# A change to a kernel

A Trainium2 kernel in raw Bass. Each change is traced through the code before it is run; then its result is given, and at the end why.

## The inputs

From the reference program:

~~~python
D_MODEL = 1024
BATCH = 1
SEQ = 256
DEPTH = 2
GRID_W = 64
CTX_LEN = 256
N_MIXERS = 3
D_FF = 4 * D_MODEL
DEEPNORM_ALPHA = (2 * DEPTH) ** 0.25
DEEPNORM_BETA = (8 * DEPTH) ** -0.25
LN_EPS = 1e-5
RMS_EPS = 1e-6
GLA_HEADS = 4
GLA_DK = D_MODEL // 2
GLA_DV = D_MODEL
GLA_HK = GLA_DK // GLA_HEADS
GLA_HV = GLA_DV // GLA_HEADS
GLA_RANK = 16
GLA_GATE_NORM = 16.0
GLA_CHUNK = 64
GLA_IN = 2 * GLA_DK + 2 * GLA_DV + 2 * GLA_RANK
SSD_DI = 2 * D_MODEL
SSD_HEADDIM = 64
SSD_HEADS = SSD_DI // SSD_HEADDIM
SSD_GROUPS = 8
SSD_REP = SSD_HEADS // SSD_GROUPS
SSD_STATE = 128
SSD_CONV = 5
SSD_CHUNK = 64
SSD_GN = SSD_GROUPS * SSD_STATE
SSD_CONV_DIM = SSD_DI + 2 * SSD_GN
SSD_IN = SSD_DI + SSD_CONV_DIM + 2 * SSD_HEADS
HY_ORDER = 2
HY_SHORT = 3
HY_EMB = 33
HY_FW = 64
HY_DECAY_TARGET = 1e-2
HY_FAST_DECAY = 0.3
HY_SLOW_DECAY = 1.5
HY_FILTER_GAIN = 0.05
HEAD_DIM = 64
ROPE_BASE = 10000.0
EPS = 1e-6
NEG_INF = -1e30
Q_BLOCK = 128
NA_HEADS = 8
NA_WIN_R = 8
NA_WIN_C = 16
def setup_inputs(seed=0):
    out = dict(first_inputs(seed))
    for name, value in second_inputs(seed + 1).items():
        if name != "x":
            out[name + "_2"] = value
    return out
def setup_inputs(seed=0):
    import zlib
    import numpy as np
    out = dict(_drawn_inputs(seed))
    spreads = {}
    factors = {'gla_b_a2': 5.122,
     'gla_norm': 8.0,
     'ssd_conv_b': 8.0,
     'ssd_d': 8.0,
     'ssd_norm': 8.0,
     'na_rpb_2': 8.0,
     'na_q_g_2': 8.0,
     'na_k_g_2': 8.0,
     'mla_cq_g_2': 8.0,
     'mla_ckv_g_2': 6.794,
     'mla_q_g_2': 8.0,
     'mla_k_g_2': 8.0,
     'diff_q_g_2': 8.0,
     'diff_k_g_2': 8.0,
     'diff_lk1_2': 5.045,
     'diff_lq2_2': 8.0,
     'diff_lk2_2': 3.063,
     'diff_subln_g_2': 3.768}
    for name, (base, spread) in spreads.items():
        noise = np.random.default_rng([zlib.crc32(name.encode()), seed]).standard_normal(out[name].shape)
        drawn = base * np.exp(spread * noise) if base else spread * noise
        out[name] = __import__('jax').numpy.asarray(drawn.astype(out[name].dtype))
    for name, factor in factors.items():
        out[name] = (out[name] * factor).astype(out[name].dtype)
    return out
~~~

## The kernel

This version passes the check below. Parts that the changes do not touch are left out, as marked.

~~~python
import math
from contextlib import ExitStack
import concourse.bass as bass
from concourse import mybir
from concourse.alu_op_type import AluOpType as ALU
F32 = mybir.dt.float32
F32R = mybir.dt.float32r
U8 = mybir.dt.uint8
ACT = mybir.ActivationFunctionType
AX_X = mybir.AxisListType.X
P = 128
D = 1024
KD = D // P
NCTX = 256
NLAT = 256
T = NCTX + NLAT
TT = T // P
CTX, LAT, ALL = (0, NCTX), (NCTX, T), (0, T)
# ... lines 19 to 25 left out
GH, GDK, GDV = 4, 128, 256
# ... lines 27 to 29 left out
SH = SG * SREP
# ... lines 31 to 35 left out
NAH, MLH, DFH = 8, 8, 4
MQK, MNOPE, MROPE = 96, 64, 32
# ... lines 38 to 44 left out
FIRST = 3
# ... lines 46 to 48 left out
AM = 2 * SLOT // P
# ... lines 50 to 67 left out
        self.banks = []
# ... lines 69 to 75 left out
    def sem(self, name):
        if name not in self.sems:
            self.sems[name] = self.ctx.enter_context(self.nc.semaphore(name))
            self.total[name] = self.base[name] = 0
        return self.sems[name]
    def tick(self, name, by=1):
        sem = self.sem(name)
        self.total[name] += by * self.times
        return sem
    def nth(self, name, n):
        self.sem(name)
        return self.base[name] + n
    def all(self, name):
        self.sem(name)
        return self.total[name]
# ... lines 91 to 95 left out
        for n, (src, kt, w) in enumerate(sources):
# ... lines 97 to 119 left out
        _, kt, w, _ = self.slots[n]
        return self.wslots[:, n % RAW, 0:kt * w].rearrange("p (k w) -> p k w", k=kt)
    def part(self, buffer, n):
        _, kt, w, _ = self.slots[n]
        return buffer[:, (self.round_nth[n] - 1) % RING, 0:kt * w].rearrange("p (k w) -> p k w", k=kt)
    def stream(self, sp, phase, ahead=False):
        first, count, _, _ = self.phases[phase]
# ... lines 127 to 143 left out
    def round_weights(self, act, upto):
        upto = min(upto, len(self.slots) - 1)
        for n in range(self.next_split["act"], upto + 1):
            if self.slots[n][3]:
                if self.round_nth[n] > RING:
                    name, count = self.split_release[self.round_nth[n] - 1 - RING]
                    act.wait_ge(self.sem(name), count)
                act.wait_ge(*self.weights_in(n))
                act.activation(self.part(self.whi_r, n), self.slot(n), ACT.Copy)\
                    .then_inc(self.tick("weights_rounded"), 1)
        self.next_split["act"] = max(self.next_split["act"], upto + 1)
    def split_weights(self, engine, name, upto):
        upto = min(upto, len(self.slots) - 1)
        for n in range(self.next_split[name], upto + 1):
            if self.slots[n][3] == name:
                engine.wait_ge(self.sem("weights_rounded"), self.round_nth[n])
                engine.tensor_tensor(self.part(self.wlo_r, n), self.slot(n), self.part(self.whi, n), ALU.subtract)\
                    .then_inc(self.tick(f"weights_split_{name}"), 1)
        self.next_split[name] = max(self.next_split[name], upto + 1)
# ... lines 163 to 181 left out
        _, engine, nth = self.tiles[g]
# ... lines 183 to 205 left out
            pe.wait_ge(self.sem("input_split"), self.nth("input_split", k + 1))
# ... lines 207 to 215 left out
        s0, _, t0, _ = self.phases[phase]
# ... lines 217 to 219 left out
        s0, _, t0, _ = self.phases[phase]
# ... lines 221 to 228 left out
    def sb(self, stack, name, shape, dt=F32):
        self.names[name] = self.names.get(name, -1) + 1
        if self.names[name]:
            name += f"_{self.names[name]}"
        return stack.enter_context(self.nc.sbuf_tensor(name, shape, dt))
# ... lines 234 to 239 left out
        b.psum = ctx.enter_context(nc.psum_tensor("psum", [P, 8, 512], F32))
# ... lines 241 to 246 left out
        b.ident = b.sb(ctx, "ident", [P, P])
        b.snake = b.sb(ctx, "snake", [P, P])
        b.ones = b.sb(ctx, "ones", [P, P])
        b.half_ones = b.sb(ctx, "half_ones", [P, P])
        b.cols = b.sb(ctx, "cols", [P, 5, P])
        b.eps = b.sb(ctx, "eps", [P, 2])
# ... lines 253 to 273 left out
C_SILU, C_LNG, C_LNB, C_CONVB = (0, 0), (0, 32), (0, 64), (0, 96)
C_NORMG, C_SSDN, C_BADA2, C_GLAN, C_GLAB, C_CQG, C_CKVG, C_SUBLN = \
# ... lines 276 to 279 left out
def column(b, where, n, rows=P):
    t = where[0] + (where[1] + n) // P
    j = (where[1] + n) % P
    return b.cols[0:rows, t, j:j + 1]
# ... lines 284 to 329 left out
        gate = tiles(d["w_in_2"][l][:, a:a + D], KD)
# ... lines 331 to 352 left out
def ada_step(b, pe, phase, i, bank, own=False):
    s0, _, t0, _ = b.phases[phase]
# ... lines 355 to 362 left out
        ins = pe.matmul(b.psum[32 * q:32 * q + 32, bank, :], b.ada_c[:, blk, k, :],
                        b.slot(n)[:, 0, q % 2 * 512:(q % 2 + 1) * 512], start=k == 0, stop=k == KD - 1,
                        skip_group_check=True)
# ... lines 366 to 371 left out
    before = ADA_ROUND[phase] + r
# ... lines 373 to 379 left out
        ins = pe.transpose(b.psum[:, bank, t * P:(t + 1) * P], b.ada_flat[:, t * P:(t + 1) * P], b.ident[:])
# ... lines 381 to 388 left out
    bias = b.cols[:, where[0], where[1] + m0:where[1] + m0 + AM].rearrange("p (q t) -> p q t", q=4)
# ... lines 390 to 406 left out
    st = ExitStack()
# ... lines 408 to 429 left out
            def _(pool):
                pool.memset(b.ada_c[:], 0.0).then_inc(b.tick("stationary_cleared"), 1)
                pool.memset(rows[:], 0.0).then_inc(b.tick("rows_cleared"), 1)
                pool.memset(b.eps[:, 0:1], LN_EPS / ALPHA ** 2)
                pool.memset(b.eps[:, 1:2], RMS_EPS)
                b.split_weights(pool, "pool", b.phases["gla_a"][0] + RING - 1)
# ... lines 436 to 508 left out
            def _(dve):
                for n in range(2 * KD):
                    dve.wait_ge(b.sem("tile_turned"), b.nth("tile_turned", n + 1))
                    dve.tensor_copy(tokens[n], b.psum[:, 5 + n % 3, 0:2 * P]).then_inc(b.tick("tile_copied"), 1)
                dve.wait_ge(b.sem("columns_turned"), b.nth("columns_turned", 1))
                dve.tensor_copy(b.cols[:, 4, :], b.psum[:, 3, 0:P])
                dve.tensor_copy(b.cols[:, 0:4, :], b.psum[:, 2, :].rearrange("p (a b) -> p a b", a=4))\
                    .then_inc(b.tick("columns_copied"), 1)
                dve.wait_ge(b.sem("columns_copied"), b.nth("columns_copied", 1))
                dve.wait_ge(b.sem("vectors_turned"), b.nth("vectors_turned", 1))
                ada_finish(b, dve, 0, ada_turned(b, 4))
def input_parts(b, st, raw=None):
    b.UH = b.sb(st, "input_hi", [P, KD, T])
    b.UL = b.sb(st, "input_lo", [P, KD, T])
    b.UH_r, b.UL_r = b.UH[:].bitcast(F32R), b.UL[:].bitcast(F32R)
    if raw is not False:
        b.raw = b.sb(st, "input_raw", [P, 2, T]) if raw is None else raw
def raw_free(b, engine, k):
    if k >= 2:
        engine.wait_ge(b.sem("input_split"), b.nth("input_split", k - 1))
# ... lines 529 to 534 left out
        ins = dve.tensor_scalar(b.raw[:, k % 2, a:e], b.H1[:, k, a:e], b.mod1[:, l, sc + k, v:v + 1],
                                b.mod1[:, l, sh + k, v:v + 1], ALU.mult, ALU.add)
    ins.then_inc(b.tick("modulated"), 1)
def round_input(b, act, k, seg):
    act.wait_ge(b.sem("modulated"), b.nth("modulated", k + 1))
    act.activation(b.UH_r[:, k, seg[0]:seg[1]], b.raw[:, k % 2, seg[0]:seg[1]], ACT.Copy)\
        .then_inc(b.tick("input_rounded"), 1)
def split_input(b, dve, k, seg):
    dve.wait_ge(b.sem("input_rounded"), b.nth("input_rounded", k + 1))
    dve.tensor_tensor(b.UL_r[:, k, seg[0]:seg[1]], b.raw[:, k % 2, seg[0]:seg[1]], b.UH[:, k, seg[0]:seg[1]],
                      ALU.subtract).then_inc(b.tick("input_split"), 1)
def residual(b, dve, l, gate, seg, g, m, rate=None):
    b.split_weights(dve, "dve", b.last_slot(g) + AHEAD)
    dve.wait_ge(b.sem("product_done"), g + 1)
    src = b.bank(g)
    if rate is not None:
        src, (a, e) = rate[1], seg
        if m:
            dve.wait_ge(*b.evacuated(g - 1))
        dve.tensor_tensor(src[:, a:e], b.bank(g)[:, a:e], rate[0], ALU.mult).then_inc(b.tick("dve_step"), 1)
        dve.wait_ge(b.sem("dve_step"), b.all("dve_step"))
# ... lines 556 to 558 left out
        ins = dve.scalar_tensor_tensor(b.H1[:, m, a:e], src[:, a:e], b.mod1[:, l, gate * KD + m, v:v + 1],
                                       b.H1[:, m, a:e], ALU.mult, ALU.add)
    ins.then_inc(b.reads_out(g), 1)
class LayerSums:
    SHIFT, SUM, SQUARES = 4, 5, 6
    RING = 4
    def __init__(self, b, st, l, gate, seg, g0, late, rate=None, sq=None, acc=None):
        self.b, self.l, self.gate, self.seg, self.g0, self.late = b, l, gate, seg, g0, late
        self.n = seg[1] - seg[0]
        self.shift = b.sb(st, "ln_shift", [P, self.n])
        self.sq = b.sb(st, "ln_sq", [P, self.RING, self.n]) if sq is None else sq
# ... lines 570 to 576 left out
            engine.wait_ge(b.sem("centred"), b.nth("centred", m + 1))
# ... lines 578 to 592 left out
        pe.wait_ge(b.sem("squares_summed"), b.nth("squares_summed", KD - 2))
# ... lines 594 to 596 left out
        pe.wait_ge(b.sem("tile_squared"), b.nth("tile_squared", KD))
# ... lines 598 to 606 left out
            act.wait_ge(b.sem("squares_summed"), b.nth("squares_summed", max(m - self.RING, 1)))
        act.activation(self.sq[:, m % self.RING, :], self.tile(m), ACT.Square).then_inc(b.tick("tile_squared"), 1)
# ... lines 609 to 611 left out
            dve.tensor_tensor(self.tile(m), self.tile(m), self.shift[:], ALU.subtract).then_inc(b.tick("centred"), 1)
# ... lines 613 to 620 left out
                dve.wait_ge(b.sem("squares_summed"), b.nth("squares_summed", m - 1))
            dve.wait_ge(b.sem("tile_squared"), b.nth("tile_squared", m + 1))
# ... lines 623 to 629 left out
                dve.wait_ge(b.sem("centred"), b.nth("centred", m + 1))
# ... lines 631 to 643 left out
    act.activation(x, x, ACT.Identity, bias=column(b, C_LNB, w), scale=column(b, C_LNG, w)).then_inc(b.tick("layer_normed"), 1)
def layer_norm_stage(b, l, i, seg, dst, follow=None, room=None):
# ... lines 646 to 648 left out
    MEAN, SUM, SQUARES, RATE = 4, 5, 6, 7
    parts = [(v, x) for v, x in enumerate((LAT, CTX)) if seg == ALL or v == 0]
    w0 = (2 * l + i) * KD
    st = ExitStack()
    with st:
        stat = b.sb(st, "ln_stat", [P, 3, TT])
# ... lines 655 to 660 left out
        with b.stage() as block:
            @block.sync
            def _(sp):
                if follow:
                    b.load(sp, follow[2] + RING + RAW - 1)
            @block.tensor
            def _(pe):
                def spread(bank, row):
                    for t in range(nt):
                        ins = pe.matmul(b.psum[:, bank, t * P:(t + 1) * P], stat[:, row, t:t + 1].broadcast_to([P, P]), b.ident[:],
                                        start=t == 0, stop=t == nt - 1, skip_group_check=True)
                    return ins
                pe.wait_ge(b.sem("mean_ready"), b.nth("mean_ready", 1))
                spread(MEAN, 0).then_inc(b.tick("mean_spread"), 1)
                pe.wait_ge(b.sem("rates_ready"), b.nth("rates_ready", 1))
                spread(RATE, 2).then_inc(b.tick("rate_spread"), 1)
                if follow:
                    b.first_products(pe, follow[2], follow[3], follow[4])
            @block.scalar
            def _(act):
# ... lines 681 to 688 left out
                for k in range(KD):
                    act.wait_ge(b.sem("scaled"), b.nth("scaled", k + 1))
                    if follow:
                        raw_free(b, act, k)
                        for v, (c, d) in parts:
                            ins = act.activation(b.raw[:, k % 2, c:d], b.H1[:, k, c:d], ACT.Identity,
                                                 bias=gains[:, 1, k, v:v + 1], scale=gains[:, 0, k, v:v + 1])
                        ins.then_inc(b.tick("modulated"), 1)
                        round_input(b, act, k, seg)
                    else:
                        act.activation(dst[:, k, a:e], tile(k), ACT.Identity, bias=column(b, C_LNB, w0 + k),
                                       scale=column(b, C_LNG, w0 + k)).then_inc(b.tick("layer_normed"), 1)
            @block.vector
            def _(dve):
                def centre(k):
                    dve.tensor_tensor(tile(k), tile(k), b.psum[:, MEAN, 0:n], ALU.subtract).then_inc(b.tick("centred"), 1)
                def scale(k):
                    dve.wait_ge(b.sem("centred"), b.nth("centred", k + 1))
                    dve.tensor_tensor(tile(k), tile(k), b.psum[:, RATE, 0:n], ALU.mult).then_inc(b.tick("scaled"), 1)
# ... lines 708 to 710 left out
                dve.tensor_tensor(mm, mu, mu, ALU.mult).then_inc(b.tick("dve_step"), 1)
                dve.wait_ge(b.sem("dve_step"), b.all("dve_step"))
                dve.scalar_tensor_tensor(var, b.psum[:, SQUARES, 0:nt], 1.0 / D, mm, ALU.mult, ALU.subtract)\
                    .then_inc(b.tick("variance_ready"), 1)
                dve.wait_ge(b.sem("deviation_ready"), b.nth("deviation_ready", 1))
# ... lines 716 to 721 left out
                dve.wait_ge(b.sem("rate_spread"), b.nth("rate_spread", 1))
# ... lines 723 to 733 left out
            def _(pool):
                if follow:
                    sh, sc = (0, KD) if follow[1] == 0 else (3 * KD, 4 * KD)
                    pool.tensor_tensor(gains[:, 0], b.mod1[:, follow[0], sc:sc + KD, :], wide(C_LNG), ALU.mult)
                    pool.tensor_tensor(gains[:, 1], b.mod1[:, follow[0], sc:sc + KD, :], wide(C_LNB), ALU.mult)\
                        .then_inc(b.tick("gains_ready"), 1)
                    pool.wait_ge(b.sem("gains_ready"), b.nth("gains_ready", 1))
                    pool.tensor_tensor(gains[:, 1], gains[:, 1], b.mod1[:, follow[0], sh:sh + KD, :], ALU.add)\
                        .then_inc(b.tick("gains_ready"), 1)
                    b.split_weights(pool, "pool", follow[2] + RING - 1)
def finish_layer(b, l, seg, dst):
# ... lines 745 to 747 left out
    st = ExitStack()
    with st:
# ... lines 750 to 757 left out
        u0, _, t0, _ = b.phases[f"ffn{l}_up0"]
        sums = LayerSums(b, st, l, 5, seg, b.phases[f"ffn{l}_down1"][2], 2, sq=hid, acc=b.raw)
        layer_norm_stage(b, l, 0, seg, b.H1, (l, 1, u0, t0, [seg] * FIRST))
        with b.stage() as block:
# ... lines 762 to 764 left out
            def _(sp):
                if second:
                    for t in range(2):
                        sp.dma_start(tok[:, t], b.dram["ctx_2"][0][t * P:(t + 1) * P].rearrange("p (k f) -> p k f", f=P))\
                            .then_inc(b.tick("tokens_in", 16), 16)
                for i in range(2):
                    b.stream(sp, f"ffn{l}_up{i}")
                    b.stream(sp, f"ffn{l}_down{i}")
# ... lines 773 to 799 left out
            def _(act):
                def round_hidden(i, j):
                    act.wait_ge(b.sem("squared"), b.nth("squared", i * HT + j + 1))
                    act.activation(hid_hi_r[:, j, :], hid[:, j % NH, :], ACT.Copy).then_inc(b.tick("hidden_rounded"), 1)
                for i in range(2):
                    for j in range(HT):
# ... lines 806 to 810 left out
                        act.activation(hid[:, j % NH, :], b.bank(g)[:, a:e], ACT.Relu).then_inc(b.reads_out(g), 1)
# ... lines 812 to 830 left out
            def _(dve):
# ... lines 832 to 835 left out
                for i in range(2):
                    for j in range(HT):
# ... lines 838 to 840 left out
                        dve.tensor_tensor(hid[:, j % NH, :], hid[:, j % NH, :], hid[:, j % NH, :], ALU.mult)\
                            .then_inc(b.tick("squared"), 1)
# ... lines 843 to 852 left out
def gla_layer(b):
    st = ExitStack()
    with st:
        qk = b.sb(st, "gla_qk", [P, GH, 2, T])
        v = b.sb(st, "gla_v", [P, TT, D])
# ... lines 858 to 867 stand in the diff
    with st:
        input_parts(b, st)
        aT = b.sb(st, "gla_a", [2 * GRANK, T])
        wa = b.sb(st, "gla_wa", [2 * GRANK, 2, GH * GDK])
# ... lines 872 to 874 left out
        with b.stage() as block:
            a0, _, at, _ = b.phases["gla_a"]
            q0, _, qt, _ = b.phases["gla_qk"]
            v0, _, vt, _ = b.phases["gla_v"]
            g0, _, gt, _ = b.phases["gla_g"]
            @block.sync
            def _(sp):
                sp.wait_ge(b.sem("padded"), b.nth("padded", 1))
                for z in range(2):
                    sp.dma_start(wa[z * GRANK:(z + 1) * GRANK, z, :], d["gla_w_a2"][0, z])\
                        .then_inc(b.tick("gate_weights_in", 16), 16)
                b.stream(sp, "gla_a")
                for phase in ("gla_qk", "gla_v", "gla_g"):
                    b.stream(sp, phase)
            @block.gpsimd
            def _(pool):
                pool.memset(wa[:], 0.0).then_inc(b.tick("padded"), 1)
                pool.memset(reset[:], 1.0).then_inc(b.tick("reset_ready"), 1)
                pool.wait_ge(b.sem("reset_ready"), b.nth("reset_ready", 1))
                pool.memset(reset[:].rearrange("p (c r) -> p c r", r=P)[:, :, 0:1], 0.0).then_inc(b.tick("reset_ready"), 1)
                b.split_weights(pool, "pool", g0 + KD - 1)
# ... lines 896 to 918 left out
            def _(act):
# ... lines 920 to 923 left out
                act.activation(aT[:], b.bank(at)[P - 2 * GRANK:P, :], ACT.Copy).then_inc(b.reads_out(at), 1)
                def log_gate(n):
# ... lines 926 to 928 left out
                    act.activation(lx[:, n % 2, :], b.psum[:, 4 + n % 4, :], ACT.Identity,
                                         bias=column(b, C_GLAB, n)).then_inc(b.tick("logit_read"), 1)
                    act.wait_ge(b.sem("logit_read"), b.nth("logit_read", n + 1))
                    for f, kw in ((ACT.Abs, {}), (ACT.Exp, {"scale": -1.0}), (ACT.Ln, {"bias": 1.0})):
                        src = lx if f == ACT.Abs else le
# ... lines 934 to 936 left out
                        else:
                            ins.then_inc(b.tick("act_step"), 1)
                            act.wait_ge(b.sem("act_step"), b.all("act_step"))
# ... lines 940 to 957 left out
                for m in range(KD):
                    b.round_weights(act, b.last_slot(gt + m) + AHEAD)
                    act.wait_ge(b.sem("product_done"), gt + m + 1)
                    act.activation(gate[:, m, :], b.bank(gt + m), ACT.Silu).then_inc(b.reads_out(gt + m), 1)
            @block.vector
            def _(dve):
# ... lines 964 to 969 left out
                for n in range(2 * GH):
                    z, h = n // GH, n % GH
                    dve.wait_ge(b.sem("softplus_ready"), b.nth("softplus_ready", n + 1))
                    dve.scalar_tensor_tensor(le[:, n % 2, :], lx[:, n % 2, :], 0.0, le[:, n % 2, :],
                                                       ALU.min, ALU.subtract).then_inc(b.tick("dve_step"), 1)
                    dve.wait_ge(b.sem("dve_step"), b.all("dve_step"))
                    if z == 0:
                        ins = dve.tensor_tensor_scan(cum[:, 0, h, :], reset[:], le[:, n % 2, :], 0.0,
                                                     ALU.mult, ALU.add)
                    else:
# ... lines 980 to 986 stand in the diff
    NL = len(SIZES)
    NI = NL + 1
    CH = T // P
    ORDER = [(0, 1, 2, 3), (1, 0, 3, 2)]
    Q = GH * NL
    st = ExitStack()
    with st:
# ... lines 994 to 998 left out
        score = b.sb(st, "gla_score", [P, 2, TT, P])
        hd = b.sb(st, "gla_hd", [P, 2, T])
        khT = b.sb(st, "gla_khT", [P, 2, T])
        qhT = b.sb(st, "gla_qhT", [P, 2, 2, T])
# ... lines 1003 to 1008 stand in the diff
        STEPS = [1, 1, 1, 2, 2, 2, 1]
        HS = sum(STEPS)
# ... lines 1011 to 1025 left out
        with b.stage() as block:
            @block.sync
            def _(sp):
                sp.dma_start(wide_masks, d["c_gla_masks"].rearrange("p (z n k) -> p z n k", z=2, k=P))\
                    .then_inc(b.tick("masks_in", 16), 16)
                sp.dma_start(diag2[:], d["c_diag2"]).then_inc(b.tick("masks_in", 16), 16)
                b.stream(sp, "ada_core")
            @block.tensor
            def _(pe):
                def scores(h, it):
# ... lines 1036 to 1041 left out
                    for t in range(TT):
                        cols = slice(t * P, (t + 1) * P)
                        l, r = (ak[:, q % 2, cols], bq[:, q % 2, cols]) if it else (kT[:, h, cols], qT[:, h, cols])
                        ins = pe.matmul(b.psum[:, SCORE[m % 2], cols], l, r, start=t == 0, stop=t == TT - 1,
                                        skip_group_check=True)
# ... lines 1047 to 1057 left out
                def addends(h, i):
# ... lines 1059 to 1061 left out
                    for z in range(2):
                        c = ORDER[z][i]
                        pe.wait_ge(b.sem("key_hat_copied"), b.nth("key_hat_copied", 2 * h + z + 1))
                        ins = pe.matmul(b.psum[:, STATE[x % 2], z * GDV:(z + 1) * GDV], kh[:, z, c, :],
                                        v[:, c, h * GDV:(h + 1) * GDV], start=z == 0, stop=z == 1, skip_group_check=True)
                    ins.then_inc(b.tick("state_addend"), 1)
                def outputs(h):
                    pe.wait_ge(b.sem("score_taken"), b.nth("score_taken", (h + 1) * NI))
                    pe.wait_ge(b.sem("state_ready"), b.nth("state_ready", 2 * (h + 1) * (CH - 1)))
# ... lines 1071 to 1076 stand in the diff
                            pe.matmul(o[:, t * P:(t + 1) * P], v[:, t, h * GDV + vt * P:h * GDV + (vt + 1) * P],
                                      score[:, h % 2, t, :], start=t == 0, stop=False, skip_group_check=True)
                        for z in range(2):
                            for i in range(1, CH):
                                c = ORDER[z][i]
                                ins = pe.matmul(o[:, c * P:(c + 1) * P], state[:, z, i - 1, vt * P:(vt + 1) * P],
                                                qhT[:, h % 2, z, c * P:(c + 1) * P], start=False,
                                                stop=z == 1 and i == CH - 1, skip_group_check=True)
                        ins.then_inc(b.tick("output_made"), 1)
                EARLY = sum(STEPS[:2])
                for h in range(GH):
# ... lines 1088 to 1091 left out
                    for n in range(NL):
# ... lines 1093 to 1101 left out
                        if n == 2 and h:
                            outputs(h - 1)
                        if n in (3, 4):
# ... lines 1105 to 1110 stand in the diff
                addends(GH - 1, 2)
                ada_turn(b, pe, "ada_core", 4, TURNED)
                outputs(GH - 1)
            @block.scalar
            def _(act):
# ... lines 1116 to 1126 left out
                def hats(h):
# ... lines 1128 to 1132 left out
                    for z in range(2):
# ... lines 1134 to 1136 left out
                        act.activation(qhT[:, h % 2, z, :], cum[:, z, h, :], ACT.Exp, scale=INV)\
                            .then_inc(b.tick("hat_factors"), 1)
                def copy_keys(h, z):
# ... lines 1140 to 1142 left out
                    act.activation(kh[:, z, :, :].rearrange("p t k -> p (t k)"), b.psum[:, TURNED, :], ACT.Copy)\
                        .then_inc(b.tick("key_hat_copied"), 1)
                def copy_output(h):
                    for vt in range(2):
# ... lines 1147 to 1152 stand in the diff
                        act.wait_ge(b.sem("vectors_biased"), b.nth("vectors_biased", r))
                    act.activation(vec, ada_turned(b, TURNED), ACT.Copy).then_inc(b.tick("vectors_copied"), 1)
                factors(0)
                for h in range(GH):
                    for n in range(NL):
                        q = h * NL + n
                        if q + 1 < Q:
                            factors(q + 1)
                        if n == 2:
# ... lines 1162 to 1167 stand in the diff
                            copy_keys(h, n - 4)
                        if (h, n) in SUMS_OUT:
                            ada_copy(b, act, "ada_core", SUMS_OUT[h, n], ADA)
                copy_vectors(4)
                copy_output(GH - 1)
            @block.gpsimd
            def _(pool):
# ... lines 1175 to 1178 left out
                for h in range(GH):
                    for n in range(NL):
# ... lines 1181 to 1185 left out
                        pool.tensor_tensor(x, x, qT[:, h, :], ALU.mult).then_inc(b.tick("query_side"), 1)
# ... lines 1187 to 1195 left out
                        if n == 3:
                            for z in range(2):
                                pool.wait_ge(b.sem("hat_factors"), b.nth("hat_factors", 2 * h + z + 1))
                                x = qhT[:, h % 2, z, :]
                                pool.tensor_tensor(x, x, qT[:, h, :], ALU.mult).then_inc(b.tick("query_hat"), 1)
# ... lines 1201 to 1204 left out
            def _(dve):
# ... lines 1206 to 1226 left out
                def key_hats(h):
                    for z in range(2):
                        dve.wait_ge(b.sem("hat_factors"), b.nth("hat_factors", 2 * h + z + 1))
                        dve.tensor_tensor(khT[:, z, :], khT[:, z, :], kT[:, h, :], ALU.mult).then_inc(b.tick("key_hat"), 1)
# ... lines 1231 to 1247 left out
                for h in range(GH):
                    for n in range(NL):
# ... lines 1250 to 1256 left out
                        dve.tensor_tensor(x, x, kT[:, h, :], ALU.mult).then_inc(b.tick("key_side"), 1)
# ... lines 1258 to 1263 left out
                            states(h, 0)
                        if n in (0, 1) and h:
                            states(h - 1, n + 1)
# ... lines 1267 to 1301 stand in the diff
                b.product(pe, wt + FIRST, lambda x: x, pairs[0:3 * KD // 2], last=False, frees=False)
                sums.tensor_shift(pe)
                b.product(pe, wt + FIRST, lambda x: x, pairs[3 * KD // 2:], first=False)
                for j in range(FIRST + 1, KD):
                    b.products(pe, "gla_out", j, ALL, b.input(ALL))
# ... lines 1307 to 1324 stand in the diff
                        for j in range(FIRST):
                            sums.scalar(act, j)
                    elif m > FIRST:
                        sums.scalar(act, m - 1)
# ... lines 1329 to 1349 stand in the diff
    with st:
        xs = b.sb(st, "ssd_x", [P, TT, SDI])
        bt = b.sb(st, "ssd_b", [P, NCTX // P, SG * SN])
# ... lines 1353 to 1365 left out
def ssd_project(b, xs, bt, bT, cT, z, s, tok, dskip, rows, pick, unit, hide):
    d = b.dram
    R = 2 * SH
    dx, de, dt, dta, cum, wt, late, raw = (s[0:R, i // 4, (i % 4) * T:(i % 4 + 1) * T] for i in range(8))
# ... lines 1370 to 1374 left out
    st = ExitStack()
    with st:
# ... lines 1377 to 1380 left out
        d0, _, dtile, _ = b.phases["ssd_dt"]
        z0, _, zt, zn = b.phases["ssd_z"]
        layer_norm_stage(b, 0, 1, ALL, b.H1, (1, 0, d0, dtile, [ALL] + [LAT] * (FIRST - 1)), tri[:, 0])
        with b.stage() as block:
            x0, _, xt, xn = b.phases["ssd_xbc"]
            @block.sync
            def _(sp):
                sp.dma_start(dskip[:], d["ssd_d"][0:1, :].broadcast_to([P, SH]))\
                    .then_inc(b.tick("scan_constants_in", 16), 16)
                for phase in ("ssd_dt", "ssd_z", "ssd_xbc"):
                    b.stream(sp, phase)
# ... lines 1392 to 1414 left out
            def _(pool):
                b.split_weights(pool, "pool", x0 + xn - 1)
            @block.scalar
            def _(act):
                def step(*a, **k):
                    act.activation(*a, **k).then_inc(b.tick("act_step"), 1)
                    act.wait_ge(b.sem("act_step"), b.all("act_step"))
                b.round_weights(act, d0 + AHEAD)
                act.wait_ge(b.sem("product_done"), dtile + 1)
                act.activation(dx[:], b.bank(dtile)[P - R:P, :], ACT.Copy).then_inc(b.reads_out(dtile), 1)
                def softplus(part):
# ... lines 1426 to 1431 left out
                    else:
                        act.activation(de[:], de[:], ACT.Ln, bias=1.0).then_inc(b.tick("softplus_ready"), 1)
                for m in range(zn):
                    b.round_weights(act, b.last_slot(zt + m) + AHEAD)
                    act.wait_ge(b.sem("product_done"), zt + m + 1)
                    act.activation(z[:, m, :], b.bank(zt + m)[:, NCTX:T], ACT.Silu).then_inc(b.reads_out(zt + m), 1)
# ... lines 1438 to 1445 left out
                act.activation(unit_r, b.ident[:], ACT.Copy).then_inc(b.tick("picks_ready"), 1)
# ... lines 1447 to 1450 left out
                act.activation(wt[:, 0:NCTX], wt[:, 0:NCTX], ACT.Exp, scale=-1.0).then_inc(b.tick("decay_factors"), 1)
# ... lines 1452 to 1470 left out
            def _(dve):
                def step(ins):
                    ins.then_inc(b.tick("dve_step"), 1)
                    dve.wait_ge(b.sem("dve_step"), b.all("dve_step"))
                dve.tensor_tensor_scan(tri[:, 0, :], b.ones[:], b.ident[:], 0.0, ALU.mult, ALU.add)\
                    .then_inc(b.tick("dve_step"), 1)
                step(dve.tensor_tensor_scan(tri[:, 1, ::-1], b.ones[:], b.ident[:, ::-1], 0.0, ALU.mult, ALU.add))
                dve.tensor_scalar(hide_r, tri[:], 1.0, 1e30, ALU.subtract, ALU.mult).then_inc(b.tick("hide_ready"), 1)
# ... lines 1479 to 1488 left out
                dve.wait_ge(b.sem("dve_step"), b.all("dve_step"))
# ... lines 1490 to 1499 left out
                def conv_tile(m):
# ... lines 1501 to 1507 left out
                    src = b.bank(xt + m)[:, c0:T].rearrange("p (s t) -> p s t", s=segs)
# ... lines 1509 to 1532 left out
def ssd_core(b, xs, bt, bT, cT, y, s, tok, dskip, rows, pick, unit, hide):
# ... lines 1534 to 1539 left out
    psum = b.psum[:].rearrange("p b n -> p (b n)")
    def heads(ap):
        return ap.rearrange("p (h w) -> p h w", w=SHD)
    def spread(ap):
        return ap.unsqueeze(2).broadcast_to([P, SH, SHD])
    st = ExitStack()
    with st:
# ... lines 1547 to 1550 left out
        SEGS, SCORE, ADA = 3, 4, (3, 5)
# ... lines 1552 to 1561 left out
        with b.stage() as block:
            @block.sync
            def _(sp):
                b.stream(sp, "ada_scan")
            @block.tensor
            def _(pe):
# ... lines 1568 to 1579 left out
                for z in range(2):
                    for t in range(2):
# ... lines 1582 to 1585 left out
                        for g in range(SG):
                            ins = pe.matmul(late(i)[:, g // 2, HW * (g % 2):HW * (g % 2) + HW], cT[:, g, t * P:(t + 1) * P],
                                            s[:, z, g * HW:(g + 1) * HW], start=g % 2 == 0, stop=g % 2 == 1,
                                            skip_group_check=True)
# ... lines 1590 to 1599 left out
                def segment(g, r, z):
# ... lines 1601 to 1605 left out
                    pe.matmul(o, pick_r[:, h:h + 1].broadcast_to([P, P]), rows_r, start=True, stop=False,
                              skip_group_check=True)
                    pe.matmul(o.rearrange("p (a t) -> p a t", t=P)[:, 0:3:2, :], unit_r,
                              hide_r[:, z, :].unsqueeze(1).broadcast_to([P, 2, P]), start=False, stop=True,
                              skip_group_check=True).then_inc(b.tick("row_spread"), 1)
                def mix(g, r):
# ... lines 1612 to 1616 left out
                    for q in range(2):
                        for t in range(2):
                            a = (q if t == 0 else 1 - q) * P
                            ins = pe.matmul(b.psum[:, 6 + g % 2, q * HW + r * SHD:q * HW + (r + 1) * SHD],
                                            main(g)[:, r, t, a:a + P], xs[:, 2 + t, h * SHD:(h + 1) * SHD],
                                            start=r == 0 and q == 0 and t == 0, stop=r == SREP - 1 and q == 1 and t == 1,
                                            skip_group_check=True)
# ... lines 1624 to 1645 left out
            def _(act):
# ... lines 1647 to 1651 left out
                for h in range(SH // 2):
                    ins = act.activation(work[:, 3, h * SHD:(h + 1) * SHD], xs[:, 1, h * SHD:(h + 1) * SHD], ACT.Copy,
                                         scale=tok[:, 5, SH + h:SH + h + 1])
# ... lines 1655 to 1740 left out
    st = ExitStack()
    with st:
        sq = b.sb(st, "ssd_sq", [P, 2, NLAT])
# ... lines 1744 to 1753 left out
            def _(sp):
                b.stream(sp, "ssd_out")
# ... lines 1756 to 1759 left out
                        pe.wait_ge(b.sem("gated"), b.nth("gated", f - 2))
# ... lines 1761 to 1774 left out
                    pe.wait_ge(b.sem("squared"), b.nth("squared", f + 1))
# ... lines 1776 to 1794 left out
                    act.wait_ge(b.sem("gated"), b.nth("gated", f + 1))
# ... lines 1796 to 1798 left out
                        act.wait_ge(b.sem("square_added"), b.nth("square_added", f - 1))
                    act.activation(sq[:, f % 2, :], yT[:, f, :], ACT.Square).then_inc(b.tick("squared"), 1)
                b.round_weights(act, w0 + 2)
                act.wait_ge(b.sem("square_added"), b.nth("square_added", NF))
# ... lines 1803 to 1866 left out
            def _(sp):
                b.load(sp, n0 + RING + RAW - 1)
            @block.tensor
            def _(pe):
                for k in range(KD):
                    pe.wait_ge(b.sem("squared"), b.nth("squared", k + 1))
                    pe.matmul(b.psum[:, 4, :], b.ones[:], sq[:, k % 2, :], start=k == 0, stop=k == KD - 1)\
                        .then_inc(b.tick("square_added"), 1)
                b.first_products(pe, n0, g0, [cols] * FIRST)
# ... lines 1876 to 1905 left out
            def _(pool):
                b.split_weights(pool, "pool", n0 + RING - 1)
# ... lines 1908 to 1973 left out
            def _(sp):
                if rope:
                    sp.dma_start(tab[:], d["c_rope_diff"]).then_inc(b.tick("rope_in", 16), 16)
                    sp.dma_start(turn[:], d["c_turn_diff"]).then_inc(b.tick("rope_in", 16), 16)
                for x in ("qk", "v", "z"):
                    b.stream(sp, f"{kind}_{x}{l}")
            @block.gpsimd
            def _(pool):
                for n in range(8):
                    b.split_weights(pool, "pool", q0 + n + AHEAD)
                    square_for_norm(b, pool, n, qt + n, tile(n), sq, P, cols[n])
                b.split_weights(pool, "pool", z0 + 3 + AHEAD)
# ... lines 1986 to 2055 left out
def project_latent(b, l, seg, m, c):
# ... lines 2057 to 2067 left out
    TURNED = 6
# ... lines 2069 to 2099 left out
            def _(sp):
                sp.dma_start(tab[:], d["c_rope_mla"]).then_inc(b.tick("rope_in", 16), 16)
                sp.dma_start(turn[:], d["c_turn_mla"]).then_inc(b.tick("rope_in", 16), 16)
                for y in ("uq", "ukv"):
                    b.stream(sp, f"mla_{y}{l}")
# ... lines 2105 to 2197 left out
                def deviation(u):
                    kind, j = units[u]
                    if kind == "q":
                        act.wait_ge(b.sem("squares_summed"), b.nth("squares_summed", u + 1))
                    else:
                        act.wait_ge(b.sem("tail_added"), b.nth("tail_added", u + 1 - NQ))
                    act.activation(dev[:, u, 0, :], ss[:, u, :], ACT.Sqrt,
                                   bias=rate[:, 0, j:j + 1] if kind == "q" else b.eps[:, 1:2], scale=1.0 / MQK)\
                        .then_inc(b.tick("deviation_ready"), 1)
# ... lines 2207 to 2311 left out
def attend_pairs(b, l, r, m, last, fill):
# ... lines 2313 to 2319 left out
    NEAR = 2 * PAIRS if near else 0
    S = fill.steps // N
    marks = fill_marks(N, S)
    OUT, SCORE, TURNED = 0, (4, 5), (6, 7)
# ... lines 2324 to 2635 left out
def deviation(b, act, gq, ss):
    act.wait_ge(b.sem("squares_summed"), b.nth("squares_summed", gq + 1))
    x = ss[:, gq, :]
    act.activation(x, x, ACT.Sqrt, bias=b.eps[:, 1:2], scale=1.0 / P).then_inc(b.tick("deviation_ready"), 1)
# ... lines 2640 to 2695 left out
def attend_maps(b, l, m, last, fill):
# ... lines 2697 to 2702 left out
    SCORE, TURNED, OUT, FLIPPED = (4, 5), 6, 7, 0
# ... lines 2704 to 2723 left out
            def _(sp):
                b.load(sp, fill.end + RAW - 1)
# ... lines 2726 to 2814 left out
            def _(pool):
                fill.pool(pool, 0, fill.steps)
# ... lines 2817 to 2895 left out
            def _(sp):
                b.stream(sp, f"mix{l}_2")
                b.stream(sp, f"merge{l}")
            @block.tensor
            def _(pe):
                for _ in mix_tensor(b, pe, l, 2, seg, oh_r, ol_r, 1):
                    pass
                b.first_products(pe, w0, wt, [seg] * FIRST)
                for j in range(FIRST, KD):
                    b.products(pe, f"merge{l}", j, seg, b.input(seg))
# ... lines 2906 to 2918 left out
            def _(pool):
                for t in range(2 * KD - 1):
                    mix_pool(b, pool, l, 2, t, seg, y, tmp)
# ... lines 2922 to 2979 left out
            def _(sp):
                sp.wait_ge(b.sem("output_ready"), b.nth("output_ready", 4))
                sp.dma_start(out[0].rearrange("(t p) n -> p t n", p=P), tok[:]).then_inc(b.tick("stored", 16), 16)
                for name, ap in (dump(b) if dump else {}).items():
                    sp.dma_start(b.dram[name], ap).then_inc(b.tick("stored", 16), 16)
                sp.wait_ge(b.sem("stored"), b.all("stored"))
# ... lines 2986 to 3053 left out
~~~

## The check

Each version is built for the chip and then run in the instruction-level simulator with its race detector on. The run must end, and the outputs must be finite and agree with the reference within bounds. A version can fail by a data race, a semaphore race, a deadlock, NaN or inf, wrong values, a read of memory that it has not written, or a refusal by the build. The simulator fills memory that was never written with NaN and refuses most reads of bytes that still belong to an earlier tile.

## Change 1, to the kernel above

~~~diff
--- before.py
+++ after.py
@@ -858,10 +858,17 @@
         gate = b.sb(st, "gla_gate", [P, KD, T])
         cum = b.sb(st, "gla_cum", [P, 2, GH, T])
         qT, kT = qk[:, :, 0, :], qk[:, :, 1, :]
+        stat = b.sb(st, "gla_stat", [P, GH, TT])
         oT = qk[:].rearrange("p h a t -> p (h a) t")
         gla_project(b, qT, kT, v, gate, cum)
-        gla_core(b, qT, kT, v, cum, oT)
-        gla_out(b, oT, gate)
+        gla_core(b, qT, kT, v, cum, oT, stat)
+        gla_out(b, oT, gate, stat)
+def add_squares(b, pe, bank, sq):
+    for vt in range(2):
+        for t in range(TT):
+            ins = pe.matmul(b.psum[:, bank, t:t + 1], sq[:, vt, t * P:(t + 1) * P], b.ones[:, 0:1],
+                            start=vt == 0 and t == 0, stop=vt == 1 and t == TT - 1, skip_group_check=True)
+    ins.then_inc(b.tick("square_added"), 1)
 def gla_project(b, qT, kT, v, gate, cum):
     d = b.dram
     st = ExitStack()
@@ -980,7 +987,7 @@
                         ins = dve.tensor_tensor_scan(cum[:, 1, h, ::-1], reset[:], le[:, n % 2, ::-1], 0.0,
                                                      ALU.mult, ALU.add)
                     ins.then_inc(b.tick("gate_summed"), 1)
-def gla_core(b, qT, kT, v, cum, oT):
+def gla_core(b, qT, kT, v, cum, oT, stat):
     d = b.dram
     INV = 1.0 / GATE_NORM
     SIZES = [P // 2] + LEVELS
@@ -1003,6 +1010,7 @@
         el = b.sb(st, "gla_el", [P, 2, 2, CH])
         kh = b.sb(st, "gla_kh", [P, 2, TT, P])
         state = b.sb(st, "gla_state", [P, 2, CH - 1, GDV])
+        sq = b.sb(st, "gla_sq", [P, 2, T])
         vec = b.ada_vec[:].rearrange("p (q t) v -> p q t v", q=4)
         wide_masks = state[:].rearrange("p z c v -> p (z c v)").rearrange("p (z n k) -> p z n k", z=2, k=P)
         OUT, STATE, SCORE, TURNED, ADA = (0, 1), (2, 3), (4, 5), 6, 7
@@ -1071,6 +1079,7 @@
                     pe.wait_ge(b.sem("query_hat"), b.nth("query_hat", 2 * (h + 1)))
                     if h:
                         pe.wait_ge(b.sem("output_copied"), b.nth("output_copied", 2 * h))
+                        pe.wait_ge(b.sem("sums_copied"), b.nth("sums_copied", h))
                     for vt in range(2):
                         o = b.psum[:, OUT[vt], :]
                         for t in range(TT):
@@ -1105,6 +1114,10 @@
                             turn_keys(h, n - 3)
                         if n in (5, 6):
                             addends(h, n - 5)
+                        if n == 5 and h:
+                            pe.wait_ge(b.sem("output_copied"), b.nth("output_copied", 2 * h))
+                            pe.wait_ge(b.sem("tile_squared"), b.nth("tile_squared", 2 * h))
+                            add_squares(b, pe, OUT[0], sq)
                         for i in range(STEPS[n]):
                             if h or n >= 2:
                                 ada_step(b, pe, "ada_core", h * HS + sum(STEPS[:n]) + i, ADA)
@@ -1147,6 +1160,15 @@
                         act.wait_ge(b.sem("output_made"), b.nth("output_made", 2 * h + vt + 1))
                         act.activation(oT[:, 2 * h + vt, :], b.psum[:, OUT[vt], :], ACT.Copy)\
                             .then_inc(b.tick("output_copied"), 1)
+                def square_output(h):
+                    act.wait_ge(b.sem("output_copied"), b.nth("output_copied", 2 * h + 2))
+                    if h:
+                        act.wait_ge(b.sem("square_added"), b.nth("square_added", h))
+                    for vt in range(2):
+                        act.activation(sq[:, vt, :], oT[:, 2 * h + vt, :], ACT.Square).then_inc(b.tick("tile_squared"), 1)
+                def copy_sums(h):
+                    act.wait_ge(b.sem("square_added"), b.nth("square_added", h + 1))
+                    act.activation(stat[:, h, :], b.psum[:, OUT[0], 0:TT], ACT.Copy).then_inc(b.tick("sums_copied"), 1)
                 def copy_vectors(r):
                     act.wait_ge(b.sem("vectors_turned"), b.nth("vectors_turned", r + 1))
                     if r:
@@ -1162,6 +1184,10 @@
                             hats(h)
                         if n == 3 and h:
                             copy_output(h - 1)
+                        if n == 4 and h:
+                            square_output(h - 1)
+                        if n == 6 and h:
+                            copy_sums(h - 1)
                         if (h, n) in VECTORS_OUT:
                             copy_vectors(VECTORS_OUT[h, n])
                         if n in (4, 5):
@@ -1267,35 +1293,34 @@
                 take_score(GH - 1, NI - 1)
                 states(GH - 1, 1)
                 states(GH - 1, 2)
-def gla_out(b, oT, gate):
+def gla_out(b, oT, gate, stat):
     st = ExitStack()
     with st:
-        input_parts(b, st)
-        squares = b.sb(st, "gla_sq", [P, 4, T])
-        sq, rstd = squares[:, 0:2], squares[:, 2:4]
+        input_parts(b, st, False)
+        squares = b.sb(st, "gla_squares", [P, 4, T])
         sums = LayerSums(b, st, 0, 2, ALL, b.phases["gla_out"][2], FIRST, sq=squares)
         with b.stage() as block:
             w0, _, wt, _ = b.phases["gla_out"]
+            LAST = GH - 1
+            RATE = (4, 5, 6, 7)
+            SUM = b.banks[wt + FIRST][0]
             @block.sync
             def _(sp):
                 b.stream(sp, "gla_out")
-            @block.gpsimd
-            def _(pool):
-                for m in range(KD):
-                    if m >= 2:
-                        pool.wait_ge(b.sem("square_added"), b.nth("square_added", m - 1))
-                    pool.tensor_tensor(sq[:, m % 2, :], oT[:, m, :], oT[:, m, :], ALU.mult)\
-                        .then_inc(b.tick("squared"), 1)
-                for m in range(KD):
-                    pool.wait_ge(b.sem("normed"), b.nth("normed", m + 1))
-                    raw_free(b, pool, m)
-                    pool.tensor_tensor(b.raw[:, m % 2, :], oT[:, m, :], gate[:, m, :], ALU.mult).then_inc(b.tick("modulated"), 1)
             @block.tensor
             def _(pe):
-                for m in range(KD):
-                    pe.wait_ge(b.sem("squared"), b.nth("squared", m + 1))
-                    pe.matmul(b.psum[:, 4 + m // 2, :], b.ones[:], sq[:, m % 2, :], start=m % 2 == 0,
-                                    stop=m % 2 == 1).then_inc(b.tick("square_added"), 1)
+                def spread(h):
+                    for t in range(TT):
+                        ins = pe.matmul(b.psum[:, RATE[h], t * P:(t + 1) * P], stat[:, h, t:t + 1].broadcast_to([P, P]), b.ident[:],
+                                        start=t == 0, stop=t == TT - 1, skip_group_check=True)
+                    ins.then_inc(b.tick("rate_spread"), 1)
+                pe.wait_ge(b.sem("rates_ready"), b.nth("rates_ready", 1))
+                for h in range(LAST):
+                    spread(h)
+                pe.wait_ge(b.sem("squared"), b.nth("squared", 2))
+                add_squares(b, pe, SUM, squares)
+                pe.wait_ge(b.sem("rates_ready"), b.nth("rates_ready", 2))
+                spread(LAST)
                 b.first_products(pe, w0, wt, [ALL] * FIRST)
                 pe.wait_ge(*b.weights_split(w0 + FIRST))
                 pairs = b.passes(w0 + FIRST, slice(0, P), b.input(ALL))
@@ -1307,18 +1332,19 @@
                 sums.tensor_last(pe)
             @block.scalar
             def _(act):
+                def deviation(h, src):
+                    act.activation(stat[:, h, :], src, ACT.Sqrt, bias=b.eps[:, 1:2], scale=1.0 / GDV)\
+                        .then_inc(b.tick("deviation_ready"), 1)
+                deviation(slice(0, LAST), stat[:, 0:LAST, :])
+                for vt in range(2):
+                    act.activation(squares[:, vt, :], oT[:, 2 * LAST + vt, :], ACT.Square).then_inc(b.tick("squared"), 1)
+                b.round_weights(act, w0)
+                act.wait_ge(b.sem("square_added"), b.nth("square_added", 1))
+                deviation(LAST, b.psum[:, SUM, 0:TT])
                 b.round_weights(act, w0 + FIRST - 1)
-                for h in range(GH):
-                    act.wait_ge(b.sem("square_added"), b.nth("square_added", 2 * h + 2))
-                    if h >= 2:
-                        act.wait_ge(b.sem("normed"), b.nth("normed", 2 * (h - 1)))
-                    act.activation(rstd[:, h % 2, :], b.psum[:, 4 + h, :], ACT.Sqrt, bias=b.eps[:, 1:2],
-                                         scale=1.0 / GDV).then_inc(b.tick("deviation_ready"), 1)
-                    if h:
-                        round_input(b, act, 2 * h - 2, ALL)
-                        round_input(b, act, 2 * h - 1, ALL)
-                round_input(b, act, KD - 2, ALL)
-                round_input(b, act, KD - 1, ALL)
+                for m in range(KD):
+                    act.wait_ge(b.sem("normed"), b.nth("normed", m + 1))
+                    act.activation(b.UH_r[:, m, :], oT[:, m, :], ACT.Copy).then_inc(b.tick("input_rounded"), 1)
                 for m in range(KD):
                     b.round_weights(act, w0 + m + AHEAD)
                     if m == FIRST:
@@ -1329,21 +1355,38 @@
                 sums.scalar(act, KD - 1)
             @block.vector
             def _(dve):
+                def gated(m):
+                    if m >= 2 * LAST:
+                        dve.wait_ge(b.sem("squared"), b.nth("squared", m - 2 * LAST + 1))
+                    dve.tensor_tensor(oT[:, m, :], oT[:, m, :], gate[:, m, :], ALU.mult).then_inc(b.tick("gated"), 1)
+                def scaled(m):
+                    dve.wait_ge(b.sem("gated"), b.nth("gated", m + 1))
+                    dve.wait_ge(b.sem("rate_spread"), b.nth("rate_spread", m // 2 + 1))
+                    dve.scalar_tensor_tensor(oT[:, m, :], oT[:, m, :], column(b, C_GLAN, m % 2), b.psum[:, RATE[m // 2], :],
+                                             ALU.mult, ALU.mult).then_inc(b.tick("normed"), 1)
+                def split(m):
+                    dve.wait_ge(b.sem("input_rounded"), b.nth("input_rounded", m + 1))
+                    dve.tensor_tensor(b.UL_r[:, m, :], oT[:, m, :], b.UH[:, m, :], ALU.subtract).then_inc(b.tick("input_split"), 1)
+                def rates(n, h):
+                    dve.wait_ge(b.sem("deviation_ready"), b.nth("deviation_ready", n))
+                    dve.reciprocal(stat[:, h, :], stat[:, h, :]).then_inc(b.tick("rates_ready"), 1)
+                gated(0)
+                rates(1, slice(0, LAST))
+                gated(1)
+                gated(2)
+                b.split_weights(dve, "dve", w0)
+                rates(2, LAST)
+                b.split_weights(dve, "dve", w0 + 1)
+                scaled(0)
                 b.split_weights(dve, "dve", w0 + FIRST - 1)
-                for h in range(GH):
-                    dve.wait_ge(b.sem("deviation_ready"), b.nth("deviation_ready", h + 1))
-                    dve.reciprocal(rstd[:, h % 2, :], rstd[:, h % 2, :]).then_inc(b.tick("dve_step"), 1)
-                    dve.wait_ge(b.sem("dve_step"), b.all("dve_step"))
-                    for vt in range(2):
-                        m = 2 * h + vt
-                        dve.scalar_tensor_tensor(oT[:, m, :], oT[:, m, :], column(b, C_GLAN, vt),
-                                                       rstd[:, h % 2, :], ALU.mult, ALU.mult)\
-                                                           .then_inc(b.tick("normed"), 1)
-                    if h:
-                        split_input(b, dve, 2 * h - 2, ALL)
-                        split_input(b, dve, 2 * h - 1, ALL)
-                split_input(b, dve, KD - 2, ALL)
-                split_input(b, dve, KD - 1, ALL)
+                scaled(1)
+                split(0)
+                for m in range(1, KD):
+                    if m + 2 < KD:
+                        gated(m + 2)
+                    if m + 1 < KD:
+                        scaled(m + 1)
+                    split(m)
                 sums.vector(dve)
 def ssd_layer(b):
     st = ExitStack()
~~~

### Trace

1. Hunks in order.
 - `gla_layer`: adds `stat` [P, 4, 4] (64 B), passed to core and out; adds `add_squares` (8 matmuls into columns 0:4 of a bank, `square_added` +1).
 - `gla_core`: adds `sq` [P, 2, 512] (4 KiB).
 - PE: `outputs` waits `sums_copied`; `add_squares` into `OUT[0]` = bank 0 at n == 5.
 - ACT: `square_output` at n == 4 (`tile_squared`), `copy_sums` at n == 6 (`sums_copied`).
 - `gla_out` setup: no `b.raw`; `squares` [P, 4, T]; the Pool block goes.
 - PE: `spread` into banks 4–7, `add_squares` into `SUM`.
 - ACT: two `deviation` calls, two squares, rounding straight from `oT`.
 - DVE: `gated`, `scaled`, `split`, `rates`.

2. `add_squares` arithmetic. Stationary `sq[:, vt, t*P:(t+1)*P]` is [128, 128] and moving `b.ones[:, 0:1]` is [128, 1], so column t receives the sum over 128 channels for 128 tokens. Do the four columns disturb one another? The start matmul at vt=0, t=0 clears the bank's written-bits; by the Trainium skill's PSUM page, t=1..3 then find clear bits and overwrite. vt=1 finds set bits and adds. The result is the 256-channel sum per token, matching `scale=1.0 / GDV`. All operands are fp32 in SBUF with an fp32 PSUM output, which is legal.

3. Bank 0 in the core. `STEPS` has seven entries indexed by n, so n runs 0..6 and both n == 5 and n == 6 occur.
 - h=1: PE runs `outputs(0)` at n=2. ACT copies it at n=3 (`output_copied` 2) and squares it at n=4 (`tile_squared` 2). PE at n=5 waits for 2 and 2, then writes bank 0. ACT at n=6 waits `square_added` 1, then reads bank 0 and raises `sums_copied` to 1.
 - h=2, n=2: `outputs(1)` waits `output_copied` 2 and `sums_copied` 1 before its start matmul into bank 0.
 - h=3: waits are 6 and 6; `copy_sums(2)` makes `sums_copied` 3, which the final `outputs(3)` awaits.
 No PE write overlaps an ACT read in bank 0 on these waits.

4. Can `sq` be overwritten while PE reads it? `square_output(1)` runs at h=2, n=4 and waits `square_added` 1, the completion of `add_squares` for head 0. `square_output(2)` waits 2. Its read of `oT` waits `output_copied` 2h+2, so the preceding ACT copies are complete. Closed by `if h: act.wait_ge(b.sem("square_added"), ...)`.

5. Could the core lock up? PE at n=5 needs ACT's n=4 squares. Ahead of them in the same trip, `addends(h, 0)` already requires `key_hat_copied` 2h+2, made by ACT at n=5, after the squares. That requirement reaches further along ACT than the new one. ACT's `square_output` at n=4 waits only for its own earlier copies and a previous head's sums. ACT at n=6 waits for PE's n=5, and its `factors(q + 1)` call stands before `copy_sums`, so the next factors are not withheld by the new wait. The waits inside `factors` are left out; no printed wait forms a cycle.

6. Is `sums_copied` also incremented by `ada_copy`, which would satisfy `outputs` early? The body of `ada_copy` is left out, so a collision cannot be excluded. The printed lines show this semaphore only in the new code.

7. `stat` in `gla_out`. Rows 0..2 were written by `copy_sums(0..2)` in the preceding stage. `deviation(slice(0, 3), ...)` takes their square root in place and makes `deviation_ready` 1. `rates(1, ...)` waits for it and makes `rates_ready` 1; PE waits for that before `spread(0..2)`. Row 3 is unwritten until `deviation(LAST, b.psum[:, SUM, 0:TT])`, which follows `square_added` 1. DVE inverts it after `deviation_ready` 2, and PE spreads it after `rates_ready` 2. No row is read unwritten. `spread` forms stat[k] times identity, so every partition gets the token's rate.

8. Startup order in `gla_out`.
 - ACT: deviation, squares 6 and 7, `round_weights(act, w0)`, wait `square_added`.
 - PE: wait `rates_ready` 1, three spreads, wait `squared` 2, add, wait `rates_ready` 2.
 - DVE: `gated(0)`, `rates(1)`, `gated(1)`, `gated(2)`, split w0, `rates(2)`.
 Does DVE's split of w0 starve `rates(2)`? It needs the rounding of w0, which ACT issues before its `square_added` wait. The splits of w0+1 and w0+2 need rounding issued after `deviation(LAST)`, which needs no DVE step later than `rates(1)`. The chain advances.

9. DVE loop. After `scaled(0)`, `scaled(1)`, `split(0)`: m=1 does gated(3), scaled(2), split(1); m=4 does gated(6), scaled(5), split(4); m=6 does scaled(7), split(6); m=7 does split(7). `scaled(5)` waits `gated` 6, and seven `gated` calls are issued by then.
 `gated(6)` overwrites `oT` in place while ACT may be squaring it: it waits `squared` 1, and `gated(7)` waits 2. Tiles 0..5 were squared in the core stage.
 `scaled(6)` waits `rate_spread` 4. `split(m)` waits ACT's `input_rounded`, and ACT waited `normed` m+1. ACT's pass at m needs `scaled(m)`, issued before `split(m)`.

10. Does gating before normalising change the value? The sums come from ungated `oT`; gate, gain and rate are all factors, so the product equals the former one up to rounding. `column(b, C_GLAN, m % 2)` matches the former `vt`. The operation takes one PSUM tensor, `RATE`, with `oT` and the column in SBUF, satisfying the PSUM page's one-tensor limit.

11. Banks 4–7 against later users. `LayerSums` uses 4, 5 and 6. `tensor_shift` on PE comes after `first_products`, whose printed input wait is on `input_split` k+1; the eighth split follows all eight `scaled` reads. Does `SUM` collide? `b.banks[wt + FIRST][0]` is filled on left-out lines. Its reader is ACT, finished before `rates_ready` 2, which PE awaits before `spread(LAST)` and every product. Even if it equalled bank 7 the order would hold; equal to 4, 5 or 6 it would overwrite part of an early rate, already spread, before DVE reads it. The first products use three tiles before it, and `LayerSums` keeps 4–6 for itself while tiles wt+3 onward are being produced, which makes that choice untenable for the passing code.

12. `squares` is reused by `LayerSums` from `sums.scalar`, on ACT after it has waited `square_added` 1, so PE's read is over. Removal of Pool also removes its producers of `modulated`; `round_input`, which waited on it, is no longer called here. The old Pool block split no weights. The absent raw buffer is not named in the new `gla_out`; the default `acc` of `LayerSums` is set on left-out lines.

13. Space: `gla_out` drops 4 KiB of raw and its squares keep 8 KiB. The core grows by 4 KiB plus 64 B; its total cannot be formed from the printed lines.

14. Weighing: no fault follows from the printed lines. The riskiest new access is the reuse of bank 0 for sums between two heads' outputs, closed by `pe.wait_ge(b.sem("sums_copied"), b.nth("sums_copied", h))`. Remaining doubts are the core's unseen space total and a name collision in `ada_copy`. The forecast is that the version passes.

Verdict before the run: it passes the check (chance of passing: 83 in 100).

### Result

The version passed the check. It also gave the right result on a Trainium2 chip.

## Why change 1 passed

A near version failed with a data race:

~~~text
RaceCondition: Single-core race (core 0)
READ(gla_squares) without proper synchronization with prior op WRITE(gla_squares) which is Activation instruction #320, but this READ is only synchronized with Activation instructions through #319.
Prior Instruction I-3398 : ACT Activation wait:S[centred]>=1 out=[dt.float32@gla_squares_set:[[2048, 128], [1, 512]]] in=[dt.float32@h1_set:[[4096, 128], [1, 512]], 0, 1, 0] func=ActivationFunctionType.Square  update:S[tile_squared]++1
[cut]
~~~

From that version to this one:

~~~diff
--- before.py
+++ after.py
@@ -1318,5 +1318,5 @@
                 for h in range(LAST):
                     spread(h)
-                pe.wait_ge(b.sem("tile_squared"), b.nth("tile_squared", 2))
+                pe.wait_ge(b.sem("squared"), b.nth("squared", 2))
                 add_squares(b, pe, SUM, squares)
                 pe.wait_ge(b.sem("rates_ready"), b.nth("rates_ready", 2))
@@ -1338,5 +1338,5 @@
                 deviation(slice(0, LAST), stat[:, 0:LAST, :])
                 for vt in range(2):
-                    act.activation(squares[:, vt, :], oT[:, 2 * LAST + vt, :], ACT.Square).then_inc(b.tick("tile_squared"), 1)
+                    act.activation(squares[:, vt, :], oT[:, 2 * LAST + vt, :], ACT.Square).then_inc(b.tick("squared"), 1)
                 b.round_weights(act, w0)
                 act.wait_ge(b.sem("square_added"), b.nth("square_added", 1))
@@ -1358,5 +1358,5 @@
                 def gated(m):
                     if m >= 2 * LAST:
-                        dve.wait_ge(b.sem("tile_squared"), b.nth("tile_squared", m - 2 * LAST + 1))
+                        dve.wait_ge(b.sem("squared"), b.nth("squared", m - 2 * LAST + 1))
                     dve.tensor_tensor(oT[:, m, :], oT[:, m, :], gate[:, m, :], ALU.mult).then_inc(b.tick("gated"), 1)
                 def scaled(m):
~~~

The easy place to break was the name of the semaphore counting the two squares of the last head in `gla_out`. `LayerSums` runs in the same stage, on the same `squares` buffer, and its scalar part raises `tile_squared` once per tile. Its readers wait by count: `dve.wait_ge(b.sem("tile_squared"), b.nth("tile_squared", m + 1))` on the vector queue, and `KD` on PE.

The near version ticked `tile_squared` for its two squares as well. Those increments are spent before the first layer-sum square, so each count was met two tiles early.

The message fits. Activation #320 is a `Square` of `h1` into `gla_squares`, waiting `centred` >= 1, so likely m = 0; the read was synchronized only through #319. The reader is not named. It is likely the vector read after the count `m + 1`, since PE's wait for 8 would already include #320.

Here the line is `ACT.Square).then_inc(b.tick("squared"), 1)`, with both `squared` waits changed to match. The old Pool producer of `squared` goes in the same change, so the printed stage has only these two increments. The rule comes from the code: a wait counts every increment of its name in the stage. That `nth` starts afresh per stage is likely; the line is left out.

The trace in hindsight. The forecast was right, but the closing reason was incomplete. Step 12 came closest: it closed the reuse of `squares` against PE's earlier read through `square_added` 1. It did not ask whether `LayerSums`' own counts stay exact, which is where the near version broke. Step 6 asked the name question only of `sums_copied`. Step 14 ranked bank 0 as the riskiest access; its ordering by `sums_copied` does hold.



Step 3's n range rests on `STEPS`, since `LEVELS` is not printed. Step 5 partly rests on the body of `factors`, step 6 on `ada_copy`, step 11 on `b.banks` and step 12 on the default `acc`. The result settles the core's space and these doubts for the runs made.

To carry over. When a change adds increments in a stage where a helper class already counts by semaphore name, list every tick of that name in the stage, including the helper's, and recompute each wait that uses it.
